# A change to a kernel

A Trainium2 kernel in raw Bass. Each change is traced through the code before it is run; then its result is given, and at the end why.

## The inputs

From the reference program:

~~~python
D_MODEL = 1024
BATCH = 1
SEQ = 512
DEPTH = 2
GRID_W = 64
CTX_LEN = 256
N_MIXERS = 2
N_CONV_LAYERS = (DEPTH + 1) // 2
N_ATTN_LAYERS = DEPTH // 2
CONV_WIDTH = 31
HEAD_DIM = 64
N_HEADS = D_MODEL // HEAD_DIM
N_KV_HEADS = N_HEADS // 4
GQA_GROUP = N_HEADS // N_KV_HEADS
QKV_DIM = (N_HEADS + 2 * N_KV_HEADS) * HEAD_DIM
WINDOW = 128
BLOCK = 128
ROPE_BASE = 10000.0
D_FF = 2816
FFN_CONV_WIDTH = 3
EPS = 1e-6
NEG = -1e30
DEPTH_2 = 1
MIX_WIDTH = D_MODEL
ATTN_HEADS = 6
ATTN_KV_HEADS = 2
ATTN_GROUP = ATTN_HEADS // ATTN_KV_HEADS
ATTN_WIDTH = ATTN_HEADS * HEAD_DIM
ATTN_KV_WIDTH = ATTN_KV_HEADS * HEAD_DIM
BLOCK_Q = 128
N_BUCKETS = 32
MAX_EXACT = N_BUCKETS // 2
MAX_DISTANCE = WINDOW
RWKV_HEADS = 6
RWKV_HEAD_DIM = 64
RWKV_WIDTH = RWKV_HEADS * RWKV_HEAD_DIM
D_DECAY_LORA = 32
D_AAA_LORA = 32
D_MV_LORA = 16
D_GATE_LORA = 64
RWKV_SHIFT_COLS = 3 * RWKV_WIDTH + D_DECAY_LORA + D_AAA_LORA + D_GATE_LORA
MEM_TOKENS = 256
MEM_HEADS = 4
CONV_WIDTH_2 = 3
def setup_inputs(seed=0):
    out = dict(first_inputs(seed))
    for name, value in second_inputs(seed + 1).items():
        if name != "x":
            out[name + "_2"] = value
    return out
def setup_inputs(seed=0):
    import zlib
    import numpy as np
    out = dict(_drawn_inputs(seed))
    spreads = {}
    factors = {'norm1_g': 3.09,
     'conv_b_pw1': 8.0,
     'conv_b_dw': 4.605,
     'conv_ln_g': 2.749,
     'conv_ln_b': 7.936,
     'conv_b_pw2': 4.519,
     'attn_sink': 64.0,
     'ffn_b_dw': 4.151,
     'attn_q_norm_2': 5.678,
     'attn_k_norm_2': 5.225,
     'attn_sinks_2': 41.488,
     'rwkv_w2_2': 8.394,
     'rwkv_k_k_2': 26.946,
     'rwkv_ln_b_2': 33.91,
     'mem_norm_g_2': 6.989,
     'mem_q_norm_2': 8.0,
     'mem_k_norm_2': 8.0,
     'conv_b_2': 11.91,
     'rel_bias_2': 4.381,
     'rwkv_a2_2': 3.026,
     'rwkv_k_a_2': 4.545,
     'rwkv_ln_w_2': 6.387,
     'ffn_norm_g_2': 2.743}
    for name, (base, spread) in spreads.items():
        noise = np.random.default_rng([zlib.crc32(name.encode()), seed]).standard_normal(out[name].shape)
        drawn = base * np.exp(spread * noise) if base else spread * noise
        out[name] = jnp.asarray(drawn.astype(out[name].dtype))
    for name, factor in factors.items():
        out[name] = (out[name] * factor).astype(out[name].dtype)
    return out
~~~

## The kernel

This version passes the check below. Parts that the changes do not touch are left out, as marked.

~~~python
from contextlib import ExitStack
import concourse.bass as bass
from concourse import mybir
import numpy as np
P = 128
D = 1024
KD = D // P
SEQ = 512
CTX = 256
TOK = SEQ + CTX
DFF = 2816
FT = DFF // P
HALF = FT // 2
HD = 64
# ... lines 15 to 18 left out
PT_RING = 3
# ... lines 20 to 32 left out
def done(n):
    return n + LEAD
# ... lines 35 to 58 left out
Q0, ROWS_OF, _q = {}, {}, 0
ROWS_AT = []
for _name, _chunks, _rows in STREAMS:
    Q0[_name], ROWS_OF[_name] = _q, _rows
# ... lines 63 to 68 left out
SHIFTED_AT = 7
NORMS = ["n10", "ln", "n20", "n11", "n21"]
NN = {s: i for i, s in enumerate(NORMS)}
def constants():
    eye = np.eye(P, dtype=np.float32)
# ... lines 74 to 84 stand in the diff
        low[d, d] = low[d, d + HD] = 1.0
        high[d + HD, d] = high[d + HD, d + HD] = 1.0
    n_freq = HD // 4
    inv = np.float32(10000.0) ** (-np.arange(n_freq, dtype=np.float32) / np.float32(n_freq))
    pos = np.arange(SEQ)
# ... lines 90 to 99 stand in the diff
    tri = np.concatenate([upto, strict], 1)
    sb, tb = s % HD, np.arange(HD)[None]
    blocks = np.concatenate([(sb < tb).astype(np.float32), np.repeat((s < HD).astype(np.float32), HD, 1)], 1)
    mask = np.concatenate([blocks, upto, strict, upto], 1)
    levels = [(sb == tb).astype(np.float32)]
    for e in range(LEVELS):
        b = 1 << e
        levels.append(((sb // (2 * b) == tb // (2 * b)) & (sb // b % 2 == 0) & (tb // b % 2 == 1)).astype(np.float32))
    second = np.concatenate([low, high, anti, tri, mask] + levels, 1)
    j = np.arange(384)
    dist = 255 - j
    inside = (dist >= 0) & (dist < 128)
    dd = np.clip(dist, 0, 127)
# ... lines 113 to 120 left out
class Program:
    def __init__(self, nc, ctx, A):
# ... lines 123 to 129 left out
        def at(name, offset, shape, dt=F32):
            return nc.alloc_sbuf_tensor_at(name, [P] + shape, dt, offset=offset)
# ... lines 132 to 173 left out
        r_s = region(8 * TOK * 4)
        self.r_s = r_s
        assert self.top <= nc.sbuf_usable_end, (self.top, nc.sbuf_usable_end)
        ln = TOK * 4
# ... lines 178 to 182 left out
        self.gate = at("gate", r_s + 6 * ln, [2, TOK])
        self.mod_t = at("mod_t", r_s + 6 * ln, [2, P])
# ... lines 185 to 200 left out
        ada_s = at("ada_s", r_s, [2, KD, 256])
# ... lines 202 to 207 left out
        assert r_pc + (2 + PT_RING) * TOK * 4 <= r_g + KD * self.vw * 4
        self.cv = at("cv", r_g + KD * self.vw * 4, [KD, TOK])
        o = r_g
        def nxt(name, shape, dt=F32):
            nonlocal o
# ... lines 213 to 219 stand in the diff
        self.k_lo = nxt("k_lo", [4, TOK], F32R)
# ... lines 221 to 230 stand in the diff
        assert o <= r_s + 8 * ln
        o = r_s
        self.p2 = nxt("p2", [3, 264])
        self.pt2 = nxt("pt2", [2, 2 * 6 * P])
        assert o <= r_s + 16 * 1024
        o = r_s + 16 * 1024
        self.bias_lo = nxt("bias_lo", [6, 2 * P], F32R)
        k2_lo = [nxt("k2_lo0", [SEQ], F32R), at("k2_lo1", self.mod_rows_at, [SEQ], F32R)]
        self.k2_lo = k2_lo
        assert o <= r_s + 8 * ln
        o = r_g
        self.k2_hi = nxt("k2_hi", [2, SEQ], F32R)
        self.fr2 = nxt("fr2", [2 * P], F32R)
# ... lines 244 to 288 left out
        self.at = at
        self.ps = ctx.enter_context(nc.psum_tensor("ps", [P, 4096], F32))
    def sem(self, name, counting=True):
        return self.ctx.enter_context(self.nc.semaphore(name))
    def pair(self, n, lo=0, hi=TOK):
        return self.ps[:, n * 1024 + lo:n * 1024 + hi]
# ... lines 295 to 312 left out
def build_in(nc, ctx, A, out, stop):
    M = Program(nc, ctx, A)
    sem = M.sem
# ... lines 316 to 324 left out
    s_kf = sem("s_kf", False)
# ... lines 326 to 329 left out
    tile_done = sem("tile_done")
    evac = sem("evac")
    ada_used = sem("ada_used")
# ... lines 333 to 337 left out
    mod_t = sem("mod_t")
# ... lines 339 to 341 left out
    stat_ready = sem("stat_ready")
# ... lines 343 to 348 left out
    half_tile = sem("half_tile")
    half_h = sem("half_h")
    half_stat = sem("half_stat")
    half_sd = sem("half_sd")
    half_rt = sem("half_rt")
    half_back = sem("half_back")
# ... lines 355 to 368 left out
    pe_taps = sem("pe_taps")
    ln_sd = sem("ln_sd")
    ln_rt = sem("ln_rt")
    ln_back = sem("ln_back")
    mu_ready = sem("mu_ready")
    mid_ready = sem("mid_ready")
    taps_ready = sem("taps_ready")
    silu_ready = sem("silu_ready")
    prod_ready = sem("prod_ready")
    ghi_ready = sem("ghi_ready")
# ... lines 379 to 384 stand in the diff
    att_s = sem("att_s")
    att_m = sem("att_m")
    att_p = sem("att_p")
    att_n = sem("att_n")
    att_t = sem("att_t")
    att_ea = sem("att_ea")
    att_ed = sem("att_ed")
    att_o = sem("att_o")
    att_h = sem("att_h")
    att_x = sem("att_x")
    fr_ready = sem("fr_ready")
    q_sum = sem("q_sum")
    q_hi = sem("q_hi")
    q_lo = sem("q_lo")
    k_lo = sem("k_lo")
# ... lines 400 to 432 left out
    def load_stream(sp, name):
        K, q0 = ROWS_OF[name], Q0[name]
# ... lines 435 to 449 left out
        for i in range(4 * full, n):
            if name == "qkv" and i == 2:
                sp.wait_ge(tile_done, done(Q0["qkv"]))
                sp.dma_start(M.kf[:, :], A["k_first"]).then_inc(s_kf, 16)
# ... lines 454 to 456 left out
    def low_stream(pool, name, first=0, last=None):
        K, q0 = ROWS_OF[name], Q0[name]
        n, full = N_CHUNKS[name], N_CHUNKS[name] // 4
        def one(it, u):
            slot = (q0 + u) % 2
            pool.wait_ge(hi_ready, done(q0 + 4 * it + u + 1))
            pool.tensor_tensor(M.w_lo[:, slot, 0:K * P], M.raw[:, slot, 0:K * P],
                               M.w_hi[:, slot, 0:K * P].bitcast(F32), ALU.subtract).then_inc(lo_ready, 1)
# ... lines 465 to 477 left out
    def low_rest(pool, name):
        K, q0 = ROWS_OF[name], Q0[name]
        for it, u in peeled_chunks(pool, N_CHUNKS[name]):
# ... lines 481 to 484 left out
            pool.tensor_tensor(M.w_lo[:, slot, 0:K * P], M.raw[:, slot, 0:K * P],
                               M.w_hi[:, slot, 0:K * P].bitcast(F32), ALU.subtract).then_inc(lo_ready, 1)
    def high(act, name, it, u):
        q0 = Q0[name]
        if isinstance(it, int):
# ... lines 490 to 492 left out
            K = ROWS_AT[q]
        else:
            K = ROWS_OF[name]
        slot = (q0 + u) % 2
        act.wait_ge(s_raw[slot], raw_count(q0, it, u + 2))
        act.wait_ge(tile_done, done(q0 + 4 * it + u + 1))
        act.activation(M.w_hi[:, slot, 0:K * P], M.raw[:, slot, 0:K * P], ACT.Copy).then_inc(hi_ready, 1)
# ... lines 500 to 504 left out
    LAT, BOTH, MEM = [(0, SEQ)], [(0, SEQ), (SEQ, CTX)], [(SEQ, CTX)]
# ... lines 506 to 510 left out
    def tile_products(pe, name, u, t0, tn, k, at=None, ends=None):
        K, q0 = ROWS_OF[name], Q0[name]
        slot, pair = (q0 + u) % 2, PW1_PAIR[u] if name == "pw1" else (q0 + u) % 4
# ... lines 514 to 516 left out
        at = t0 if at is None else at
        o = M.pair(pair, at, at + tn)
        first, last = ends or (k == 0, k == K - 1)
# ... lines 520 to 522 left out
    def chunk_start(pe, name, it, u):
        q0 = Q0[name]
# ... lines 525 to 527 left out
        else:
            pe.wait_ge(evac, done(q0 + 4 * it + u - 3))
    def products(pe, name, it, u, segs, from_g=0):
        chunk_start(pe, name, it, u)
        for n, (t0, tn) in enumerate(segs):
# ... lines 533 to 536 left out
        mm.then_inc(tile_done, 1)
    LAG = 3
    def first_two(pe, name, segs, norm, between=None):
        for step in range(KD + LAG):
            for u, k in ((0, step), (1, step - LAG)):
# ... lines 542 to 551 left out
                if k == KD - 1:
                    mm.then_inc(tile_done, 1)
# ... lines 554 to 556 left out
    def first_two_halves(pe, name, norm, count):
        i, ni = NN[norm], SPLIT.index(norm)
        for part, (t0, t1) in enumerate(PARTS[norm][:count]):
            for step in range(KD + HALF_LAG):
                if part == 0 and step == 0:
                    half_sums(pe, norm, 1)
                if part == 0 and step == 2:
                    half_roots(pe, norm, 1)
                for u, k in ((0, step), (1, step - HALF_LAG)):
                    if not 0 <= k < KD:
                        continue
                    if k == 0 and part == 0:
                        chunk_start(pe, name, 0, u)
                    if u == 0 and part == 0:
                        pe.wait_ge(half_x, done(8 * ni + k + 1))
                    elif u == 0:
                        pe.wait_ge(x_ready, done(8 * i + k + 1))
                    mm = tile_products(pe, name, u, t0, t1 - t0, k)
                    if k == KD - 1 and part == count - 1:
                        mm.then_inc(tile_done, 1)
    def last_two_halves(pe, name):
        norm = EARLY[name]
        at = {"pw2": (2, 7), "down01": (0, 5), "wo": (0, 5)}[name]
        for m, part in ((6, 0), (7, 0), (6, 1), (7, 1)):
# ... lines 581 to 589 left out
            mm.then_inc(tile_done if part else half_tile, 1)
# ... lines 591 to 602 left out
    def first_two_down(pe, name, segs, from_g):
        for u, ks in ((0, range(0, HALF - 1)), (1, range(0, 5)), (0, (HALF - 1,)), (1, range(5, HALF))):
# ... lines 605 to 611 left out
            if ks[-1] == HALF - 1:
                mm.then_inc(tile_done, 1)
# ... lines 614 to 663 left out
    def ada_load(sp, n):
        layer, column = (0, ADA_FIRST + n) if n < 12 else (1, n - 12) if n < 36 else (0, ADA_FIRST + 12 + n - 36)
        sp.wait_ge(ada_used, done(ADA_FIRST + n - 3))
        sp.dma_start(M.ada_ring[n % 4], ada_src[:, layer, :, column * 256:(column + 1) * 256])\
            .then_inc(s_ring[n % 4], 16)
    def pw1_sp(sp):
# ... lines 670 to 678 left out
        def pair(n):
            for t in (2 * n, 2 * n + 1):
                if t < REST:
                    ada_load(sp, t)
# ... lines 683 to 685 left out
        sp.wait_ge(ada_used, done(ADA_FIRST))
# ... lines 687 to 722 left out
    def start_act(act):
        for k in range(KD):
            act.wait_ge(start_t, done(k + 1))
            act.activation(M.h[:, k, :], M.pair(k % 3), ACT.Copy).then_inc(start_c, 1)
        for n, bank in enumerate(PRM_BANKS):
# ... lines 728 to 736 left out
    mod_dram = nc.dram_tensor("mod_scratch", (2, 2 * 6 * D), F32, kind="Internal").ap()
# ... lines 738 to 740 left out
    def ada_products(pe, weights, n):
# ... lines 742 to 744 left out
        at = mods_at(g) + n % 4 // 2 * P
# ... lines 746 to 750 left out
        mm.then_inc(ada_used, 2)
    def ada_pe(pe):
# ... lines 753 to 762 left out
        mm.then_inc(mod_t, 1)
# ... lines 764 to 773 left out
    def group_act(act, g, layer, column):
# ... lines 775 to 777 left out
        rows_ = M.mod_rows[:, g % 4 * 256:(g % 4 + 1) * 256]
# ... lines 779 to 782 left out
        at = layer * 6 * D + column
        dst = mod_dram[:, at:at + 1024].rearrange("s (j q c) -> s q j c", j=2, q=4)
# ... lines 785 to 803 left out
    def pw1_pe(pe):
# ... lines 805 to 810 left out
        first, second, third = pairs_of(0)
# ... lines 812 to 875 left out
    mem_t = sem("mem_t")
# ... lines 877 to 879 left out
        i, pair, w = NN[name], norm_pair(name), NORM_W[name]
        pe.wait_ge(evac, done(NORM_Q[name]))
        pe.wait_ge(sq_used, done(7 * i + 7))
        for t0, tn in (BOTH if w == TOK else LAT):
# ... lines 884 to 894 left out
        t0, t1 = PARTS[norm][part]
# ... lines 896 to 906 left out
    def square_act(act, name, n):
        before = sums_before(name)
        t0, t1 = piece_cols(name, n)
# ... lines 910 to 923 left out
        dst = M.n_sq[:, n % 2, t0:t1] if n else M.n_t[:, 0, t0:t1]
# ... lines 925 to 928 left out
        t0, t1 = piece_cols(name, n)
# ... lines 930 to 934 left out
        t0, t1 = PARTS[norm][part]
# ... lines 936 to 944 left out
        t0, t1 = PARTS[norm][part]
        return M.gate[0:(t1 - t0) // P, which, SEQ + part * P:SEQ + (part + 1) * P]
    def half_root_act(act, norm, part):
        t0, t1 = PARTS[norm][part]
# ... lines 949 to 956 left out
        t0, t1 = PARTS[norm][part]
        nb = (t1 - t0) // P
        at = part_cols(norm, part)[0]
# ... lines 960 to 969 left out
        t0, t1 = PARTS[norm][0]
# ... lines 971 to 974 left out
        t0, t1 = PARTS[norm][0]
# ... lines 976 to 985 left out
        t0, t1 = PARTS[norm][0]
# ... lines 987 to 991 left out
        t0, t1 = PARTS[norm][0]
# ... lines 993 to 996 left out
        t0, t1 = PARTS[norm][1]
        return M.n_t[:, 1, t0:t1]
    def rest_tile(norm, k):
        t0, t1 = PARTS[norm][1]
# ... lines 1001 to 1006 left out
        t0, t1 = PARTS[norm][1]
# ... lines 1008 to 1014 left out
    def rest_pool(pool, norm):
        t0, t1 = PARTS[norm][1]
        ni = SPLIT.index(norm)
        def low(k):
# ... lines 1019 to 1099 left out
            self.high, self.x, self.sq, self.sum = (sem(f"{name}_{x}") for x in ("high", "x", "sq", "sum"))
# ... lines 1101 to 1105 left out
    mix_stat, mix_t, mix_sd = sem("mix_stat"), sem("mix_t"), sem("mix_sd")
    ffn2_stat, ffn2_sd = sem("ffn2_stat"), sem("ffn2_sd")
    scaled = sem("scaled")
    def parts_act(act, X, k):
        t0, t1 = X.cols
# ... lines 1111 to 1122 left out
        for n, g in enumerate(X.squares):
            dst = M.n_sq if k else M.n_t
# ... lines 1125 to 1127 left out
        t0, t1 = X.cols
# ... lines 1129 to 1184 left out
    def norm_act(act, name):
        i, pair, w = NN[name], norm_pair(name), NORM_W[name]
# ... lines 1187 to 1202 left out
        for k in range(KD):
# ... lines 1204 to 1209 left out
            dst = M.n_y[:, k % 2, :]
# ... lines 1211 to 1215 left out
    def norm_dve(dve, name):
        i, pair, w = NN[name], norm_pair(name), NORM_W[name]
# ... lines 1218 to 1228 left out
        def low(k):
# ... lines 1230 to 1238 left out
    def prime(eng, sems):
        for s_ in sems:
            eng.drain().then_inc(s_, LEAD)
# ... lines 1242 to 1251 left out
    out_t = sem("out_t")
# ... lines 1253 to 1257 left out
    def finish_pe(pe):
        pe.wait_ge(h_ready, done(H[h_count[order[-1]]]))
        pe.wait_ge(evac, done(q_end))
        pe.wait_ge(x_ready, done(8 * sum(st in NN for st in order)))
        for t in range(SEQ // P):
            for k in range(KD):
                mm = pe.transpose(M.pair(t, k * P, (k + 1) * P), M.h[:, k, t * P:(t + 1) * P], ident)
            mm.then_inc(out_t, 1)
    def finish_dve(dve):
        for t in range(SEQ // P):
            dve.wait_ge(out_t, done(t + 1))
# ... lines 1269 to 1274 left out
    M.rows_out_t = rows_out
# ... lines 1276 to 1282 left out
    def pw1_dve(dve):
        q0 = Q0["pw1"]
        cw = COL["conv_w_dw"]
        def gated(j):
            dve.wait_ge(tile_done, done(q0 + 2 * j + 2))
# ... lines 1288 to 1295 left out
        for j in range(8):
            dve.wait_ge(v_ready, done(j + 1))
            dve.wait_ge(pe_taps, done(j + 1))
# ... lines 1299 to 1313 left out
            dve.tensor_tensor(M.pair(j % 2), M.pc[:, j % 2, :], M.pair(j % 2), ALU.add).then_inc(tap_done, 1)
    SUMS = POOL_TAPS - 1
    def tap_act(act, j, n):
# ... lines 1317 to 1323 left out
        dst = M.pt[:, m % PT_RING, :] if n else M.pc[:, j % 2, :]
        tap = PE_TAPS + n
        c = COL["conv_w_dw"] + tap * 8 + j
        for t0, t1, at in ((0, SEQ, VLAT), (SEQ, TOK, VCTX)):
# ... lines 1328 to 1330 left out
    def sum_pool(pool, j, n):
# ... lines 1332 to 1336 left out
        pool.tensor_tensor(acc, acc, M.pt[:, m % PT_RING, :], ALU.add).then_inc(pool_tap, 1)
    def pw1_act(act):
        groups = 0
        def sigmoid(j):
            act.wait_ge(tile_done, done(Q0["pw1"] + 2 * j + 1))
# ... lines 1342 to 1376 left out
    def copy_conv(act, j):
        pair = j % 2
# ... lines 1379 to 1381 left out
        act.drain().then_inc(evac, 2)
    def mean_pe(pe):
        pair = Q0["pw2"] % 4
        pe.wait_ge(evac, done(Q0["pw2"] - 4))
# ... lines 1386 to 1390 left out
        mm.then_inc(mu_ready, 1)
# ... lines 1392 to 1395 left out
    def ln_pe(pe):
        i = NN["ln"]
        pe.wait_ge(evac, done(NORM_Q["ln"]))
        for k in range(KD):
# ... lines 1400 to 1403 left out
            mm.then_inc(sq_used if k < KD - 1 else stat_ready, 1)
# ... lines 1405 to 1408 left out
        mm.then_inc(ln_back, 1)
# ... lines 1410 to 1417 left out
    def ln_root_act(act):
        act.wait_ge(stat_ready, done(NN["ln"] + 1))
        act.activation(ln_row(1), ln_rows(), ACT.Sqrt, scale=1.0 / D, bias=M.one[0:6, 0:1]).then_inc(ln_sd, 1)
    def ln_root_dve(dve):
        dve.wait_ge(ln_sd, done(1))
        dve.reciprocal(ln_row(0), ln_row(1)).then_inc(ln_rt, 1)
        dve.wait_ge(ln_back, done(1))
    def diag_pool(pool, j):
        if j >= 2:
            pool.wait_ge(pe_taps, done(j - 1))
# ... lines 1428 to 1449 left out
    def mean_dve(dve):
        pair = Q0["pw2"] % 4
        dve.wait_ge(mu_ready, done(1))
        for k in range(KD):
            dve.scalar_tensor_tensor(out=M.cv[:, k, :], in0=M.pair(pair), scalar=-1.0 / D, in1=M.cv[:, k, :],
                                     op0=ALU.mult, op1=ALU.add).then_inc(cv_cent, 1)
    def pw2_act(act):
        q0 = Q0["pw2"]
# ... lines 1458 to 1463 left out
        def piece(n):
            m, part = PIECES[n]
            if part:
                act.wait_ge(tile_done, done(q0 + m + 1))
            else:
                act.wait_ge(half_tile, done(m - 5))
            gains(m, [(part, BOTH[part])])
        for m in range(6):
            high(act, "pw2", m // 4, m % 4)
            act.wait_ge(tile_done, done(q0 + m + 1))
# ... lines 1474 to 1477 left out
    def pw2_dve(dve):
        q0 = Q0["pw2"]
        def piece(n):
# ... lines 1481 to 1484 left out
            if part:
                ins.then_inc(evac, 1)
            dve.drain().then_inc(h_ready if part else half_h, 1)
        for m in range(6):
            dve.wait_ge(f_res, done(m + 1))
            dve.tensor_tensor(M.h[:, m, :], M.pair((q0 + m) % 4), M.h[:, m, :], ALU.add).then_inc(evac, 1)
# ... lines 1491 to 1501 left out
    def up_act(act, b, hf, w):
        name = f"up{b}{hf}"
        q0, g0 = Q0[name], HALF * (2 * b + hf)
        zero_tap = SHIFTS[b].index(0)
        for i in range(2 * HALF):
# ... lines 1507 to 1513 left out
            if b == 2:
                act.wait_ge(scaled, done(g + (1 - 4 * HALF)))
            else:
                act.wait_ge(tile_done, done(q0 + 4 * it + u + 1))
# ... lines 1518 to 1526 left out
            act.activation(g_hi[:, bass.ds(j, 1), 0:w], M.pair(pb, 0, w), ACT.Copy).then_inc(ghi_ready, 1)
    def up_dve(dve, b, hf, w):
        name = f"up{b}{hf}"
        q0, g0 = Q0[name], HALF * (2 * b + hf)
        segs = [(0, SEQ)] + ([(SEQ, TOK)] if w == TOK else [])
        g_hi, g_lo = (M.g2_hi, M.g2_lo) if b == 2 else (M.g_hi, M.g_lo)
        for it, u in chunks(dve, 2 * HALF):
            if b == 2:
                o = M.pair((q0 + u) % 4, 0, w)
                dve.wait_ge(tile_done, done(q0 + 4 * it + u + 1))
                ins = dve.tensor_tensor(o, o, M.rt[:, :], ALU.mult)
                if u % 2:
                    ins.then_inc(scaled, 1)
# ... lines 1540 to 1561 left out
            dve.tensor_tensor(g_lo[:, bass.ds(j, 1), 0:w], M.pair(pb, 0, w),
                              g_hi[:, bass.ds(j, 1), 0:w].bitcast(F32), ALU.subtract).then_inc(g_ready, 1)
            dve.drain().then_inc(evac, 2)
# ... lines 1565 to 1574 left out
    def piece_dve(dve, name, n, gain):
        m, part = PIECES[n]
        norm, q0 = EARLY[name], Q0[name]
        t0, t1 = PARTS[norm][part]
        a, b = part_cols(norm, part)
        if part:
            dve.wait_ge(tile_done, done(q0 + m + 1))
        else:
            dve.wait_ge(half_tile, done(2 * SPLIT.index(norm) + m - 5))
        o = M.h[:, m, t0:t1]
        dve.scalar_tensor_tensor(out=o, in0=M.pair((q0 + m) % 4, a, b), scalar=gain, in1=o, op0=ALU.mult, op1=ALU.add)
        if part:
            dve.drain().then_inc(evac, 1)
        dve.drain().then_inc(h_ready if part else half_h, 1)
    def down_dve(dve, b, hf, w):
        name = f"down{b}{hf}"
        q0 = Q0[name]
# ... lines 1592 to 1594 left out
        for m in range(8):
# ... lines 1596 to 1598 left out
            dve.wait_ge(tile_done, done(q0 + m + 1))
# ... lines 1600 to 1607 left out
            dve.drain().then_inc(evac, 1)
# ... lines 1609 to 1612 left out
        def __init__(self, scores, nk, parts, place, at=0, sink=None):
# ... lines 1614 to 1621 left out
    class Attention:
        def __init__(self, groups, p, pt, before):
# ... lines 1624 to 1638 left out
            self.last = [max(u for u, n in enumerate(self.group_of) if n == g) for g in range(len(groups))]
        def after_all(self):
            return (self.u0 + len(self.units), self.g0 + len(self.groups), self.t0 + len(self.pieces),
                    self.ea0 + self.brought_a[-1], self.ed0 + self.brought_d[-1])
        def groups_at(self, u, lag):
# ... lines 1644 to 1650 stand in the diff
            if u >= 2:
                pe.wait_ge(att_p, done(X.u0 + u - 1))
            for off, n, lhs, rhs, first in x.scores:
                mm = pe.matmul(M.pair(u % 2, off, off + n), lhs, rhs, start=first, stop=True, skip_group_check=True)
            mm.then_inc(att_s, 1)
        def turn(u):
            x = X.units[u]
            pe.wait_ge(att_n, done(X.u0 + u + 1))
            for m, (k0, nk, _) in enumerate(x.parts):
                j = X.piece[u] + m
                if j >= 3:
                    eng, count = X.pieces[j - 3]
                    if eng == "A":
                        pe.wait_ge(att_ea, done(X.ea0 + count))
                    else:
                        pe.wait_ge(att_ed, done(X.ed0 + count))
                for k in range(0, nk, P):
                    mm = pe.transpose(M.ps[:, X.turn_ps(j) + k:X.turn_ps(j) + k + P],
                                      X.p[:, u % 3, k0 + k:k0 + k + P], ident)
                mm.then_inc(att_t, 1)
        def values(g, quarter):
            grp, e = X.groups[g], X.last[g]
            if quarter == 0:
                pe.wait_ge(att_ea, done(X.ea0 + X.brought_a[e]))
                pe.wait_ge(att_ed, done(X.ed0 + X.brought_d[e]))
                if g:
                    pe.wait_ge(att_x, done(X.g0 + g))
            todo = list(grp.products(X.pt[:, g % 2, :]))
            for o, v, rhs, first, last in todo[quarter * len(todo) // 4:(quarter + 1) * len(todo) // 4]:
                mm = pe.matmul(o, v, rhs, start=first, stop=last, skip_group_check=True)
            if quarter == 3:
# ... lines 1682 to 1687 stand in the diff
            if 0 <= u - TURN < n_u:
                turn(u - TURN)
            for quarter in range(4):
                for g in X.groups_at(u, VALUES + quarter):
                    values(g, quarter)
    def bring_out(eng, copy, X, u, which, turned, brought):
        x, g = X.units[u], X.group_of[u]
        for m, (k0, nk, by) in enumerate(x.parts):
# ... lines 1696 to 1699 left out
            if g >= 2:
                eng.wait_ge(att_o, done(X.g0 + g - 1))
            at = X.turn_ps(j)
            copy(x.place(X.pt[:, g % 2, :])[:, k0 // P:(k0 + nk) // P, :],
                 M.ps[:, at:at + nk].rearrange("p (t k) -> p t k", k=P)).then_inc(brought, 1)
    def att_dve(dve, X):
        n_u = len(X.units)
        def negated(u):
            x, b = X.units[u], u % 4
            dve.wait_ge(att_s, done(X.u0 + u + 1))
            dve.tensor_reduce(M.sm_max[:, b:b + 1], M.pair(u % 2, x.at, x.at + x.nk), AX.X, ALU.max)
            dve.drain()
            if x.sink:
                dve.tensor_scalar(M.sm_neg[:, b:b + 1], M.sm_max[:, b:b + 1], -SCALE, x.sink[1], ALU.mult, ALU.min)\
                    .then_inc(att_m, 1)
            else:
                dve.tensor_scalar(M.sm_neg[:, b:b + 1], M.sm_max[:, b:b + 1], -SCALE, None, ALU.mult).then_inc(att_m, 1)
        def inverse(u):
            x, b = X.units[u], u % 4
            dve.wait_ge(att_p, done(X.u0 + u + 1))
# ... lines 1720 to 1725 left out
            dve.tensor_scalar(p, p, M.sm_rd[:, b:b + 1], None, ALU.mult).then_inc(att_n, 1)
        def low(g):
            grp = X.groups[g]
            dve.wait_ge(att_h, done(X.g0 + g + 1))
            dve.tensor_tensor(grp.lo, grp.acc, grp.hi.bitcast(F32), ALU.subtract).then_inc(att_x, 1)
# ... lines 1731 to 1739 left out
    def att_act(act, X):
        n_u = len(X.units)
        def exps(u):
            x, b = X.units[u], u % 4
            act.wait_ge(att_m, done(X.u0 + u + 1))
            if u >= 3:
                act.wait_ge(att_t, done(X.t0 + X.turned[u - 3]))
# ... lines 1747 to 1750 left out
            act.drain().then_inc(att_p, 1)
        def copy(dst, src):
            return act.activation(dst, src, ACT.Copy)
        def high_part(g):
            grp = X.groups[g]
            act.wait_ge(att_o, done(X.g0 + g + 1))
            act.activation(grp.hi, grp.acc, ACT.Copy).then_inc(att_h, 1)
        for u in range(n_u + LOW):
            if u < n_u:
                exps(u)
            if 0 <= u - OUT_A < n_u:
# ... lines 1762 to 1816 stand in the diff
                products(pe, "qkv", n // 4, n % 4, qkv_segs(n // 4, n % 4))
            if n == 2:
# ... lines 1819 to 1826 stand in the diff
            dve.wait_ge(q_hi, done(n + 1))
# ... lines 1828 to 1882 stand in the diff
        out_ = []
        for g in range(4):
            for i in range(4):
                lo, hi = max(i - 1, 0), min(i + 1, 3)
# ... lines 1887 to 1889 left out
                for r in range(4):
# ... lines 1891 to 1893 left out
                    scores = [(at, nb, q, M.k_hi[:, g, lo * P:(hi + 1) * P], True),
                              (at, nb, q, M.k_lo[:, g, lo * P:(hi + 1) * P], False)]
# ... lines 1896 to 1904 left out
                def products(pt, g=g, tiles=list(range(lo, hi + 1)) + [4, 5]):
                    pt4 = pt.rearrange("p (t r k) -> p t r k", r=4, k=P)
                    for n, t in enumerate(tiles):
                        for a in (0, 1):
                            yield (M.ps[a * HD:(a + 1) * HD, OUT_BANK * 512:OUT_BANK * 512 + 2 * P]
                                   .rearrange("p (c k) -> p c k", c=2),
                                   M.vt[:, t, g * HD:(g + 1) * HD], pt4[:, n, a::2, :], n == 0, n == len(tiles) - 1)
                t_ = slice(i * P, (i + 1) * P)
                out_.append(Group(heads, products,
                                  M.ps[:, OUT_BANK * 512:OUT_BANK * 512 + 2 * P].rearrange("p (c k) -> p c k", c=2),
                                  M.x_hi[:, 2 * g:2 * g + 2, t_], M.x_lo[:, 2 * g:2 * g + 2, t_]))
        return out_
# ... lines 1917 to 1927 stand in the diff
        q0 = Q0["wo"]
        def piece(n):
            m = PIECES[n][0]
            piece_dve(dve, "wo", n, M.mods[:, 48 + 16 + m, 0:1])
        for m in range(6):
            dve.wait_ge(tile_done, done(q0 + m + 1))
            o = M.h[:, m, 0:SEQ]
            dve.scalar_tensor_tensor(out=o, in0=M.pair((q0 + m) % 4, 0, SEQ), scalar=M.mods[:, 48 + 16 + m, 0:1],
                                     in1=o, op0=ALU.mult, op1=ALU.add).then_inc(evac, 1)
# ... lines 1937 to 1972 left out
    T_S = Steps("step_t", [f"head{i}" for i in (6, 7, 0, 1, 2, 3, 4, 5)] + ["mkd", "rr", "kd", "vt", "mv", "bias"]
                + ["ss"] + [f"z{n}" for n in N4] + [f"a{c}" for c in C3]
                + ["g0", "cum0", "cum1", "nrm0", "bonus0", "nrm1", "g1", "cum2", "bonus1", "nrm2", "g2", "bonus2"]
                + [x for n in N4 for x in tensor_steps(n)] + ["x0a3", "ua3", "x0b3", "ub3", "y3", "yt3"])
    S_S = Steps("step_s", ["fr", "sq6", "rms6", "sq7", "rms7", "sq0", "rms0", "sq1", "rms1", "sq2", "qhi0", "rms2", "sq3",
                           "qhi1", "rms3", "sq4", "qhi2", "os7", "rms4", "sq5", "os8", "rms5", "qhi4", "os9", "qhi5",
                           "mkhi", "os10", "os11", "rr", "os12", "khi", "vt", "os13", "mv", "os14", "os15", "bhi",
                           "os16", "low"]
                + [f"sig{n}" for n in N4] + [f"a{c}" for c in C3] + ["rt", "g0", "cend0", "exp0", "cend1", "exp1", "g1", "cend2",
                                                                   "exp2", "g2", "zero", "ez"]
                + [x for n in N4 for x in scalar_steps(n)] + ["x0a3", "ua3", "x0b3", "ub3", "sd3", "yt3", "hi3"])
    V_S = Steps("step_v", ["fr", "head6", "head7", "head0", "head1", "qlo0", "head2", "qlo1", "head3", "qlo2", "y7", "head4",
                           "y8", "head5", "qlo4", "y9", "qlo5", "y10", "mklo", "y11", "y12", "y13", "klo", "y14",
                           "y15", "y16", "blo"] + [f"z{n}" for n in N4]
                + ["rk0", "roots", "rk1", "kn0", "bonus0", "abc0", "rk2", "kn1", "bonus1", "abc1", "kn2", "bonus2", "abc2"]
                + ["ezs"]
                + [x for n in N4 for x in vector_steps(n)] + ["lo2", "var3", "yn3", "y33", "lo3"])
# ... lines 1990 to 2000 left out
    def tables_act(act):
        act.wait_ge(tile_done, done(Q0["mem_kv"]))
# ... lines 2003 to 2015 left out
    def mem_turn_pe(pe, k):
# ... lines 2017 to 2021 left out
        mm.then_inc(mem_t, 1)
# ... lines 2023 to 2033 left out
    def head_square(act, j):
        i = HEADS[j]
        x, w, _, _ = head_tile(i)
        act.wait_ge(evac, done(Q0["w_in"] + i + 1 if i < 6 else Q0["mem_kv"] + i - 5))
# ... lines 2038 to 2062 left out
        V_S.mark(dve.scalar_tensor_tensor(out=x if i in (3, 6, 7) else odd(r, w), in0=x, scalar=M.col(gain),
                                          in1=odd(r, w), op0=ALU.mult, op1=ALU.mult), f"head{i}")
# ... lines 2065 to 2084 left out
        q0 = Q0["w_in"]
# ... lines 2086 to 2184 left out
    def w_in_dve(dve):
        q0 = Q0["w_in"]
# ... lines 2187 to 2189 left out
        for u in range(4):
            dve.wait_ge(tile_done, done(Q0["mem_kv"] + u + 1))
            dve.tensor_tensor(M.mkv[:, u, :], M.pair((Q0["mem_kv"] + u) % 4, SEQ, TOK), M.rm[:, :], ALU.mult)\
                .then_inc(evac, 1)
        mix_stats_dve(dve)
        def add_previous(p):
            c = W_IN_ORDER[p]
            S_S.after(dve, f"os{p}")
            dve.scalar_tensor_tensor(out=M.pj[:, c, 1:SEQ], in0=M.pair((q0 + p) % 4, 0, SEQ - 1),
                                     scalar=M.col("rwkv_mu_2", c - 5), in1=M.pj[:, c, 1:SEQ], op0=ALU.mult, op1=ALU.add)\
                .then_inc(evac, 1)
        for p in range(17):
            dve.wait_ge(tile_done, done(q0 + p + 1))
            o = M.pair((q0 + p) % 4, 0, SEQ)
            if p < SHIFTED_AT:
                dve.tensor_tensor(M.pj[:, W_IN_ORDER[p], :], o, M.rt0[:, :], ALU.mult).then_inc(evac, 1)
# ... lines 2206 to 2242 left out
    def groups2():
        out_ = []
        for i in range(4):
# ... lines 2246 to 2259 left out
            def products(pt, tiles=list(range(lo, i + 1))):
                pt4 = pt.rearrange("p (t r k) -> p t r k", r=6, k=P)
                for g in (0, 1):
                    for n, t in enumerate(tiles):
                        for a in (0, 1):
                            first = 3 * g + (g + a) % 2
# ... lines 2266 to 2274 left out
        for hh in range(4):
            rows_ = slice(HD * (hh % 2), HD * (hh % 2) + HD)
# ... lines 2277 to 2349 left out
    def rw_pre_act(act):
# ... lines 2351 to 2361 left out
        def gate(c):
# ... lines 2363 to 2395 left out
    def rw_pre_pe(pe):
# ... lines 2397 to 2412 left out
        def gate(c):
# ... lines 2414 to 2458 left out
        at = (6 + hh % 2) * 512 + (hh // 2) * HD
        return M.ps[:, at:at + HD]
    def bank(b, n=384, at=0):
# ... lines 2462 to 2635 left out
        for half in (0, 1):
# ... lines 2637 to 2643 left out
    def w_out_part(pe, u_, ks):
# ... lines 2645 to 2648 left out
        if ks == LATE:
            mm.then_inc(tile_done, 1)
# ... lines 2651 to 2703 left out
        for half in (0, 1):
# ... lines 2705 to 2797 left out
    def w_out_dve(dve):
        q0 = Q0["w_out"]
# ... lines 2800 to 2803 left out
        for m in range(8):
# ... lines 2805 to 2807 left out
            dve.wait_ge(tile_done, done(q0 + m + 1))
            o = M.h[:, m, 0:SEQ]
            dve.tensor_tensor(o, M.pair((q0 + m) % 4, 0, SEQ), o, ALU.add).then_inc(evac, 1)
# ... lines 2811 to 2813 left out
    M.n_param_dma = count_param_dmas()
# ... lines 2815 to 2827 left out
    def _(pool):
        prime(pool, [rest_t, P_S.sem, lo_ready, zero_ready, diag_ready, pool_tap, tap_prod])
# ... lines 2830 to 2860 left out
            if name == "pw1":
                pw1_pool(pool)
            elif name != "pw2":
                low_stream(pool, name)
    @block.scalar
# ... lines 2866 to 2872 stand in the diff
        start_act(act)
        for st in order:
            if st == "final":
                tables_act(act)
            if st == "ffn2_norm":
# ... lines 2878 to 2890 left out
            if st == "pw1":
                pw1_act(act)
                act.wait_ge(mod_ready, done(2))
            if st == "pw2":
                pw2_act(act)
# ... lines 2896 to 2902 stand in the diff
            if st in ("ffn0", "ffn1", "ffn2"):
                b, w = int(st[3]), TOK if st == "ffn0" else SEQ
                for hf in (0, 1):
                    up_act(act, b, hf, w)
# ... lines 2907 to 2913 stand in the diff
                mean_pe(pe)
                ln_pe(pe)
            if st == "n10":
                ada_pe(pe)
            elif st in NN and st != "ln" and st not in SPLIT:
# ... lines 2919 to 2921 left out
            if st == "mixers":
                pe.wait_ge(evac, done(Q0["w_out"]))
                S_S.after(pe, "mv")
                V_S.after(pe, "blo")
                att_pe(pe, ATT2)
# ... lines 2927 to 2930 left out
            if st == "pw1":
                pw1_pe(pe)
            if st == "pw2":
                stream_pe(pe, "pw2", lambda it, u: BOTH, norm="ln")
# ... lines 2935 to 2941 stand in the diff
                stream_pe(pe, "wo", lambda it, u: LAT)
            if st in ("ffn0", "ffn1", "ffn2"):
                b, segs = int(st[3]), BOTH if st == "ffn0" else LAT
                for hf in (0, 1):
# ... lines 2946 to 2949 left out
                    else:
                        stream_pe(pe, f"down{b}{hf}", lambda it, u: segs, from_g=HALF * (2 * b + hf + 1))
        finish_pe(pe)
    @block.vector
# ... lines 2954 to 2960 stand in the diff
            if st == "ln":
                mean_dve(dve)
            if st in NN and st not in SPLIT:
                norm_dve(dve, st)
# ... lines 2965 to 3014 left out
~~~

## The check

Each version is built for the chip and then run in the instruction-level simulator with its race detector on. The run must end, and the outputs must be finite and agree with the reference within bounds. A version can fail by a data race, a semaphore race, a deadlock, NaN or inf, wrong values, a read of memory that it has not written, or a refusal by the build. The simulator fills memory that was never written with NaN and refuses most reads of bytes that still belong to an earlier tile.

## Change 1, to the kernel above

~~~diff
--- before.py
+++ after.py
@@ -74,11 +74,6 @@
     ones = np.ones((P, P), np.float32)
     head = np.kron(np.eye(2, dtype=np.float32), np.ones((HD, HD), np.float32))
     base = np.concatenate([eye, ones, head], 1)
-    rot = np.zeros((P, P), np.float32)
-    for h in (0, HD):
-        for d in range(HD // 2):
-            rot[h + d + HD // 2, h + d] = -1.0
-            rot[h + d, h + d + HD // 2] = 1.0
     low = np.zeros((P, P), np.float32)
     high = np.zeros((P, P), np.float32)
     for d in range(HD):
@@ -90,10 +85,11 @@
     row, col = (pos // 64).astype(np.float32), (pos % 64).astype(np.float32)
     ang = np.concatenate([row[None] * inv[:, None], col[None] * inv[:, None]], 0).astype(np.float32)
     cos, sin = np.tile(np.cos(ang), (4, 1)), np.tile(np.sin(ang), (4, 1))
+    sin = sin * np.repeat(np.array([-1, 1, 1, -1], np.float32), HD // 2)[:, None]
     q, k = np.arange(P)[:, None], np.arange(P)[None]
     before = np.where(k >= q, 0.0, NEG).astype(np.float32)
     after = np.where(k <= q, 0.0, NEG).astype(np.float32)
-    first = np.concatenate([rot, low, high, cos, sin, before, after], 1)
+    first = np.concatenate([cos, sin, before, after], 1)
     anti = eye[:, ::-1].copy()
     s, t = q, k
     strict, upto = (s < t).astype(np.float32), (s <= t).astype(np.float32)
@@ -213,7 +209,7 @@
             t = at(name, o, shape, dt)
             o += int(np.prod(shape)) * 4
             return t
-        self.kf = nxt("kf", [3 * P + 2 * SEQ + 2 * P])
+        self.kf = nxt("kf", [2 * SEQ + 2 * P])
         self.q2 = nxt("q2", [8, 2, SEQ], F32R)
         r_k = o
         self.k_hi = nxt("k_hi", [4, TOK], F32R)
@@ -221,10 +217,10 @@
         self.fr = nxt("fr", [4 * P], F32R)
         self.nsk = nxt("nsk", [16])
         assert o <= r_g + 2 * HALF * TOK * 4, o - r_g
-        self.v_ = at("v_", r_k + 2 * TOK * 4, [2, TOK])
-        self.k_ = at("k_", r_k + 6 * TOK * 4, [2, TOK])
+        self.v_ = at("v_", r_s + 2 * ln, [2, TOK])
+        self.k_ = at("k_", r_s + 4 * ln, [2, TOK])
         self.vt = at("vt", r_x + KD * TOK * 4, [KD, TOK])[:, 0:6, SEQ:TOK]
-        self.qs = at("qs", r_s, [4, SEQ])
+        self.qs = at("qs", r_s, [2, SEQ])
         o = self.mod_rows_at
         self.p1 = nxt("p1", [3, 648])
         self.pt1 = nxt("pt1", [2, 5 * 4 * P])
@@ -379,6 +375,7 @@
     g_ready = sem("g_ready")
     f_res = sem("f_res")
     rope_r = sem("rope_r")
+    rope_u = sem("rope_u")
     rope_c = sem("rope_c")
     turn_t = sem("turn_t")
     turn_c = sem("turn_c")
@@ -1644,7 +1641,7 @@
             return [g for g, e in enumerate(self.last) if e + lag == u]
         def turn_ps(self, j):
             return (TURN_BANK + j % 3) * 512
-    def att_pe(pe, X):
+    def att_pe(pe, X, first=None):
         n_u = len(X.units)
         def scores(u):
             x = X.units[u]
@@ -1682,6 +1679,8 @@
                 mm.then_inc(att_o, 1)
         scores(0)
         scores(1)
+        if first:
+            first()
         for u in range(n_u + VALUES + 3):
             if u + 2 < n_u:
                 scores(u + 2)
@@ -1762,55 +1761,66 @@
                 bring_out(act, copy, X, u - OUT_A, "A", att_t, att_ea)
             for g in X.groups_at(u, HIGH):
                 high_part(g)
-    kf_rot, kf_low, kf_high = (M.kf[:, i * P:(i + 1) * P] for i in range(3))
-    kf_cos, kf_sin = M.kf[:, 3 * P:3 * P + SEQ], M.kf[:, 3 * P + SEQ:3 * P + 2 * SEQ]
-    kf_mask = 3 * P + 2 * SEQ
+    kf_cos, kf_sin = M.kf[:, 0:SEQ], M.kf[:, SEQ:2 * SEQ]
+    kf_mask = 2 * SEQ
     def qkv_segs(it, u):
         return LAT if not isinstance(it, int) or 4 * it + u < 8 else BOTH
+    QUARTERS = [slice(32 * i, 32 * i + 32) for i in range(4)]
+    def rope_ps(n):
+        return M.pair((Q0["qkv"] + n) % 4, SEQ, 2 * SEQ)
+    def qkv_ps(n, t0=0, t1=SEQ):
+        return M.pair((Q0["qkv"] + n) % 4, t0, t1)
+    def key_rows(g):
+        return slice(HD * (g % 2), HD * (g % 2) + HD)
+    BOTH_ROWS = (slice(0, HD), slice(HD, P))
     def qkv_act(act):
         q0 = Q0["qkv"]
         def split(n):
             act.wait_ge(q_sum, done(n + 1))
             act.activation(M.q2[0:HD, n, 0, :], rope_ps(n)[0:HD, :], ACT.Copy)
             act.activation(M.q2[HD:P, n, 1, :], rope_ps(n)[HD:P, :], ACT.Copy).then_inc(q_hi, 1)
+        def crossed(n):
+            if n >= 2:
+                act.wait_ge(rope_u, done(n - 1))
+            a, b = QUARTERS[0:2]
+            act.activation(M.qs[a, n % 2, :], qkv_ps(n)[b, :], ACT.Copy)
+            act.activation(M.qs[b, n % 2, :], qkv_ps(n)[a, :], ACT.Copy).then_inc(rope_r, 1)
+        def keys_high(g):
+            act.wait_ge(rope_c, done(g // 2 + 1))
+            for half in BOTH_ROWS:
+                ins = act.activation(M.k_hi[half, g, :], M.k_[key_rows(g), g // 2, :], ACT.Copy)
+            ins.then_inc(turn_c, 1)
         for n in range(12):
             high(act, "qkv", n // 4, n % 4)
+            if n == 10:
+                keys_high(2)
+                keys_high(3)
             act.wait_ge(tile_done, done(q0 + n + 1))
-            pr = (q0 + n) % 4
-            if n < 8:
-                if n >= 4:
-                    act.wait_ge(q_sum, done(n - 3))
-                act.activation(M.qs[:, n % 4, :], M.pair(pr, 0, SEQ), ACT.Copy).then_inc(evac, 1)
+            if 8 <= n < 10:
+                act.activation(M.k_[:, n - 8, SEQ:TOK], qkv_ps(n, SEQ, TOK), ACT.Copy)
+            if n < 10:
+                crossed(n)
             else:
-                dst = (M.k_ if n < 10 else M.v_)[:, n % 2, :]
-                act.activation(dst, M.pair(pr), ACT.Copy).then_inc(evac, 1)
+                act.activation(M.v_[:, n % 2, :], qkv_ps(n, 0, TOK), ACT.Copy).then_inc(evac, 1)
             if n == 4:
                 act.wait_ge(s_kf, 16)
                 act.activation(M.fr[:, 0:2 * P], M.kb[:, 0:2 * P], ACT.Copy)
                 act.activation(M.fr[:, 2 * P:4 * P], M.kf[:, kf_mask:kf_mask + 2 * P], ACT.Copy).then_inc(fr_ready, 1)
             if 2 <= n < 10:
                 split(n - 2)
-    def rope_tiles():
-        return [M.qs[:, i % 4, :] for i in range(8)] + [M.k_[:, i, 0:SEQ] for i in range(2)]
-    def rope_ps(n):
-        return M.pair((Q0["qkv"] + n) % 4, SEQ, 2 * SEQ)
+            if n == 9:
+                keys_high(0)
+                keys_high(1)
     def qkv_pe(pe):
-        q0 = Q0["qkv"]
-        def rope_free(n):
-            if n < 8:
-                pe.wait_ge(q_lo, done(n + 1))
-            else:
-                pe.wait_ge(rope_c, done(n - 7))
-        def rotate(n):
-            pe.wait_ge(evac, done(q0 + n + 1))
+        first_two_halves(pe, "qkv", "n11", 1)
+        for n in range(12):
             if n >= 4:
-                rope_free(n - 4)
-            pe.matmul(rope_ps(n), kf_rot, rope_tiles()[n], start=True, stop=True).then_inc(rope_r, 1)
-        first_two_halves(pe, "qkv", "n11", 1)
-        pe.wait_ge(s_kf, 16)
-        for n in range(12):
-            if n >= 8:
-                rope_free(n - 4)
+                if n < 8:
+                    pe.wait_ge(q_lo, done(n - 3))
+                else:
+                    pe.wait_ge(q_lo, done(min(n - 3, 8)))
+            if n >= 12 - 2:
+                pe.wait_ge(evac, done(Q0["qkv"] + n - 1))
             if n == 8:
                 pe.wait_ge(x_ready, done(8 * (NN["n11"] + 1)))
             if n >= 2:
@@ -1819,8 +1829,6 @@
                 pe.wait_ge(half_sd, done(2 * SPLIT.index("n11") + 2))
             if n == 3:
                 pe.wait_ge(rest_r, done(SPLIT.index("n11") + 1))
-            if 1 <= n <= 10:
-                rotate(n - 1)
     def qkv_dve(dve):
         dve.wait_ge(s_kf, 16)
         def low(n):
@@ -1828,55 +1836,42 @@
             dve.tensor_tensor(M.q2[HD:P, n, 0, :], rope_ps(n)[0:HD, :], M.q2[0:HD, n, 0, :].bitcast(F32), ALU.subtract)
             dve.tensor_tensor(M.q2[0:HD, n, 1, :], rope_ps(n)[HD:P, :], M.q2[HD:P, n, 1, :].bitcast(F32),
                               ALU.subtract).then_inc(q_lo, 1)
-        for n, x in enumerate(rope_tiles()):
-            dve.wait_ge(evac, done(Q0["qkv"] + n + 1))
-            dve.tensor_tensor(M.gate[:, n % 2, 0:SEQ], x, kf_cos, ALU.mult)
+        def keys_low(g):
+            dve.wait_ge(turn_c, done(g + 1))
+            rows_ = key_rows(g)
+            for half in BOTH_ROWS:
+                ins = dve.tensor_tensor(M.k_lo[half, g, :], M.k_[rows_, g // 2, :], M.k_hi[rows_, g, :].bitcast(F32),
+                                        ALU.subtract)
+            ins.then_inc(k_lo, 1)
+        for n in range(10):
+            a, b = QUARTERS[2:4]
+            ps = qkv_ps(n)
             dve.wait_ge(rope_r, done(n + 1))
-            dve.tensor_tensor(rope_ps(n), rope_ps(n), kf_sin, ALU.mult)
-            dve.drain()
+            dve.tensor_tensor(M.gate[:, n % 2, 0:SEQ], ps, kf_cos, ALU.mult)
+            dve.tensor_tensor(rope_ps(n)[a, :], ps[b, :], kf_sin[b, :], ALU.mult)
+            dve.tensor_tensor(rope_ps(n)[b, :], ps[a, :], kf_sin[a, :], ALU.mult)
+            dve.tensor_tensor(rope_ps(n)[0:HD, :], M.qs[0:HD, n % 2, :], kf_sin[0:HD, :], ALU.mult).then_inc(rope_u, 1)
+            dve.drain().then_inc(evac, 1)
             if n < 8:
                 dve.tensor_tensor(rope_ps(n), rope_ps(n), M.gate[:, n % 2, 0:SEQ], ALU.add).then_inc(q_sum, 1)
             else:
-                dve.tensor_tensor(x, rope_ps(n), M.gate[:, n % 2, 0:SEQ], ALU.add).then_inc(rope_c, 1)
+                dve.tensor_tensor(M.k_[:, n - 8, 0:SEQ], rope_ps(n), M.gate[:, n % 2, 0:SEQ], ALU.add).then_inc(rope_c, 1)
             if n == 5:
                 dve.tensor_scalar(M.nsk[:, :], M.sinks[:, 0:16], -1.0, None, ALU.mult).then_inc(fr_ready, 1)
             if 1 <= n <= 8:
                 low(n - 1)
-    DUP_PAIR = (0, 1, 0, 1)
-    def prep_pe(pe):
+        for g in range(4):
+            keys_low(g)
+    def values_turned_pe(pe):
         pe.wait_ge(evac, done(Q0["wo"]))
-        pe.wait_ge(q_lo, done(8))
-        def both_halves(g):
-            if g == 0:
-                pe.wait_ge(rope_c, done(2))
-            if g >= 2:
-                pe.wait_ge(k_lo, done(g - 1))
-            for t0, tn in BOTH:
-                mm = pe.matmul(M.pair(DUP_PAIR[g], t0, t0 + tn), (kf_low, kf_high)[g % 2], M.k_[:, g // 2, t0:t0 + tn],
-                               start=True, stop=True)
-            mm.then_inc(turn_t, 1)
-        both_halves(0)
-        both_halves(1)
         for t in range(6):
             for c in range(2):
                 at = 2048 + t * 256 + c * P
                 mm = pe.transpose(M.ps[:, at:at + P], M.v_[:, c, t * P:(t + 1) * P], ident)
         mm.then_inc(turn_t, 1)
-        both_halves(2)
-        both_halves(3)
-    def prep_act(act):
-        for g in range(4):
-            act.wait_ge(turn_t, done(g + 1 + g // 2))
-            act.activation(M.k_hi[:, g, :], M.pair(DUP_PAIR[g]), ACT.Copy).then_inc(turn_c, 1)
-            if g == 1:
-                act.wait_ge(turn_t, done(3))
-                act.activation(M.vt, M.ps[:, 2048:2048 + 1536].rearrange("p (t c) -> p t c", c=256), ACT.Copy)\
-                    .then_inc(turn_c, 1)
-    def prep_dve(dve):
-        for g in range(4):
-            dve.wait_ge(turn_c, done(g + 1 + g // 2))
-            dve.tensor_tensor(M.k_lo[:, g, :], M.pair(DUP_PAIR[g]), M.k_hi[:, g, :].bitcast(F32), ALU.subtract)\
-                .then_inc(k_lo, 1)
+    def values_turned_act(act):
+        act.wait_ge(turn_t, done(1))
+        act.activation(M.vt, M.ps[:, 2048:2048 + 1536].rearrange("p (t c) -> p t c", c=256), ACT.Copy).then_inc(turn_c, 1)
     def groups1():
         eye_r = M.fr[:, 0:P]
         before, after = M.fr[:, 2 * P:3 * P], M.fr[:, 3 * P:4 * P]
@@ -1917,11 +1912,10 @@
     ATT1 = Attention(groups1(), M.p1, M.pt1, (0, 0, 0, 0, 0))
     def attn_pe(pe):
         pe.wait_ge(fr_ready, done(2))
-        pe.wait_ge(turn_c, done(5))
+        pe.wait_ge(q_lo, done(8))
         pe.wait_ge(k_lo, done(4))
-        att_pe(pe, ATT1)
+        att_pe(pe, ATT1, lambda: values_turned_pe(pe))
     def attn_dve(dve):
-        prep_dve(dve)
         dve.wait_ge(fr_ready, done(2))
         att_dve(dve, ATT1)
     def wo_dve(dve):
@@ -2866,7 +2860,7 @@
     def _(act):
         prime(act, [mod_rows, hi_ready, start_c, sc_ready, sq_ready, rms_ready, ln_sd, half_sd, half_y, rest_r, rest_y, y_ready, gate_ready, cv_ready,
                     mid_ready, silu_ready, ghi_ready, f_res, mem_ready, MIX.high, MIX.sq, MEMO.high, MEMO.sq, FFN2.high, FFN2.sq, mix_sd,
-                    ffn2_sd, turn_c, fr_ready, q_hi, att_p, att_ea, att_h, S_S.sem])
+                    ffn2_sd, turn_c, rope_r, fr_ready, q_hi, att_p, att_ea, att_h, S_S.sem])
         rows_load(act)
         ada_first_load(act, range(ADA_BY_ACT))
         act.wait_ge(zero_ready, done(1))
@@ -2896,7 +2890,7 @@
             if st == "qkv":
                 qkv_act(act)
             if st == "attn":
-                prep_act(act)
+                values_turned_act(act)
                 att_act(act, ATT1)
             if st == "wo":
                 plain_high(act, "wo")
@@ -2907,7 +2901,7 @@
                     plain_high(act, f"down{b}{hf}")
     @block.tensor
     def _(pe):
-        prime(pe, [ln_back, half_tile, half_stat, half_back, pe_taps, mod_t, tile_done, ada_used, start_t, stat_ready, mu_ready, mem_t, out_t, mix_stat, ffn2_stat, rope_r, turn_t, att_s, att_t, att_o, T_S.sem])
+        prime(pe, [ln_back, half_tile, half_stat, half_back, pe_taps, mod_t, tile_done, ada_used, start_t, stat_ready, mu_ready, mem_t, out_t, mix_stat, ffn2_stat, turn_t, att_s, att_t, att_o, T_S.sem])
         start_pe(pe)
         for st in order:
             if st == "ln":
@@ -2935,7 +2929,6 @@
             if st == "qkv":
                 qkv_pe(pe)
             if st == "attn":
-                prep_pe(pe)
                 attn_pe(pe)
             if st == "wo":
                 pe.wait_ge(att_x, done(16))
@@ -2954,7 +2947,7 @@
     def _(dve):
         prime(dve, [ln_rt, half_h, half_rt, half_t, half_x, sq_used, evac, mod_ready, rstd_ready, t_ready, x_ready, h_ready, v_ready, tap_done, cv_cent,
                     taps_ready, prod_ready, g_ready, out_c, MIX.x, MIX.sum, MEMO.x, MEMO.sum, FFN2.x, FFN2.sum,
-                    mix_t, scaled, rope_c, q_sum, q_lo, k_lo, att_m, att_n, att_ed, att_x, V_S.sem])
+                    mix_t, scaled, rope_u, rope_c, q_sum, q_lo, k_lo, att_m, att_n, att_ed, att_x, V_S.sem])
         dve.wait_ge(start_c, done(3 + KD))
         dve.drain().then_inc(h_ready, 8)
         for st in order:
~~~

### Trace

1. Diff, in order.
   - Constants: `rot` goes; `sin` gets signs [-1,1,1,-1] per 32 rows; `first` becomes cos, sin, before, after (1280 columns).
   - `kf` shrinks to 1280 words. `v_` moves to r_s+2·ln, `k_` to r_s+4·ln, and `qs` becomes [2, SEQ].
   - New semaphore `rope_u`.
   - `att_pe` takes a callback, run after `scores(0)` and `scores(1)`.
   - `qkv_act`, `qkv_pe` and `qkv_dve` are rewritten: rotation by partition-shifted copies; `evac` from DVE for n<10 and from ACT for n=10, 11; keys split on ACT and DVE.
   - `prep_*` becomes `values_turned_*`; `attn_pe` waits change.
   - Prime lists: `rope_r` to ACT, `rope_u` to DVE.

2. Is the rotation the same mathematically? Old: out[h+d] = -x[h+d+32], out[h+d+32] = x[h+d], each times sin. `ang` has 32 rows and is tiled four times, so sin is equal in every quarter.
   - Rows 0-63: `qs[0:32]` = x[32:64] with sign -1, `qs[32:64]` = x[0:32] with +1.
   - Rows 64-95: ps[96:128]·kf_sin[96:128], sign -1. Rows 96-127: ps[64:96]·kf_sin[64:96], sign +1.
   
   All four agree. `k_first` is 512+512+256 = 1280 wide, matching `kf`, and `kf_mask = 1024` reaches the masks.

3. Operand legality. Each new DVE multiply has one PSUM input (`ps`) and one SBUF input, or two SBUF inputs both starting at partition 0. The Trainium skill warns that a second PSUM input reads as zeros, and of two SBUF inputs in different quadrants; `keys_low` takes `k_` and `k_hi` both at `rows_`, so neither applies. Only the output shifts partition, as in the retained `low`. Outputs into PSUM are fp32.

4. Space. ln = 3072. `qs` fills r_s to +4096, `v_` +6144 to +12288, `k_` +12288 to +18432, and `gate` starts at +18432. No overlap. `k_hi` no longer holds `v_` beneath it, as it must not now that it is written while values arrive.
   Could norm scratch in r_s still be live? `k_` is first written by ACT at n=8 after `tile_done`; PE issued chunk 8 only after `x_ready` of all of n11. `qs` is a subset of its old bytes.

5. ACT/DVE order, first trip n=0: ACT waits `tile_done`, copies both quarters, increments `rope_r`. DVE waits `s_kf`, then `rope_r` 1, multiplies, increments `rope_u`, drains into `evac`, adds, increments `q_sum`. The add reads `rope_ps` and `gate` only after the drain. At n=2, `crossed` waits `rope_u` done(1) before reusing slot 0, which is DVE's read at n=0.

6. PSUM reuse, middle trip n=8. Pair of 8 is that of 4. Products write columns 0:768, including the `rope_ps(4)` bank. PE waits `q_lo` done(5), which is `low(4)`, itself after `split(4)`. `chunk_start` waits `evac` for chunk 4. Columns 512:768 are copied to `k_` by ACT before `crossed(8)` increments `rope_r`, so DVE overwrites that bank afterwards; the Trainium skill gives ScalarE a strict FIFO. Chunks 10 and 11 wait `q_lo` 7 and 8, covering `rope_ps(6)` and `rope_ps(7)`.

7. Can the removed `rotate` order matter for n11's statistics in PSUM? PE waits `rest_r` at n=3, formerly ahead of `rotate(2)`. DVE now writes `rope_ps(2)` via `rope_r` 3. `rest_r` is primed on ACT, and the fully printed `qkv_act` never increments it, while chunk 4 needs it; hence ACT's increments precede `qkv_act`, and therefore `rope_r`. The bank itself is in lines left out, but the order holds anyway.

8. Two engines raise `evac`. Could ACT's increment for chunk 10 come before DVE's for 9 and satisfy a wait early? ACT at n=10 first runs `keys_high(2)`, which waits `rope_c` done(2); DVE gives that at n=9 after its tenth `evac`. So the count rises in chunk order. PE's waits q0+9 and q0+10 are met by DVE increments only.

9. Same-engine dependency on `k_`: ACT writes columns SEQ:TOK at n=8 and reads them in `keys_high(0)`. Between lies `rope_r` 9 to DVE, then `rope_c` 1 back to ACT. DVE writes columns 0:SEQ and reads them in `keys_low` after `turn_c`, which follows `rope_c`. Both loops pass through a completion.

10. Deadlock. DVE's `low(n-1)` needs `split(n-1)` at ACT's n+1, which needs chunk n+1; PE there needs `q_lo` n-2, that is `low(n-3)`, from DVE's n-2. At the tail, chunk 10 needs `low(6)` and `evac` of 8; chunk 11 needs `low(7)` and `evac` of 9; `split(7)` runs at ACT's n=9, needing chunk 9 only. No cycle.

11. Attention start. `scores(0)` and `scores(1)` now run before `evac` done(Q0["wo"]). They write pairs 0 and 1. `k_lo` 4 comes from `turn_c` 4, before ACT's copies of chunks 10 and 11. Would values still lie in pairs 0 or 1? The stream table is left out; the printed stages give pw1 16, pw2 8, and two of (22+8), i.e. 84, so qkv starts at pair 0: keys in 0 and 1, values in 2 and 3. This agrees with the removed code, which put key duplication in pairs 0, 1 on the same footing. Pairs 0 and 1 were last read before `rope_c` 2. The transposes go to columns 2048-3583 and wait for `evac` of both value chunks.

12. The removed `turn_c` done(5) wait guarded `vt`. Who orders `turn(0)`, which may reuse those banks, after ACT's read? `values_turned_act` precedes `att_act`; `exps(0)` drains into `att_p`, DVE's `inverse` waits it and gives `att_n`, and `turn(0)` waits `att_n`. `values` follows `turn` through `att_ea` and `att_ed`, so `vt` is written by then. `turn_t` done(1) matches its single increment. `vt` overwrites x_lo columns whose qkv reads are complete.

13. `fr_ready`: ACT's at n=4 precedes `rope_r` 6, hence DVE's at n=5. `rope_r` and `rope_u` are primed by their own incrementing engines.

14. Weighing: no fault is established. The riskiest access is the early scores into pairs 0 and 1, closed by `pe.wait_ge(k_lo, done(4))` together with the pair numbering; the remaining doubt is that numbering and other hidden users of r_s. The forecast is a pass.

Verdict before the run: it passes the check (chance of passing: 82 in 100).

### Result

The version passed the check. It also gave the right result on a Trainium2 chip.

## Why change 1 passed

A near version failed with a data race:

~~~text
PsumBankConflict: PSUM bank conflict (core 0): Activation READ(ps) and the earlier DVE READ(ps) both use PSUM bank 0, partitions 32-63, and nothing orders them: the earlier instruction is DVE instruction #725 and engine Activation is only synchronized with DVE instructions through #724.
Prior Instruction I-17913 : DVE TensorTensor wait:S[tile_done]>=93 out=[dt.float32@gate_87_set:[[1536, 128], [1, 512]]] in=[dt.float32@ps_set:[[4096, 128], [1, 512]], dt.float32@kf_107_set:[[1280, 128], [1, 512]]] op=AluOpType.mult 
[cut]
~~~

From that version to this one:

~~~diff
--- before.py
+++ after.py
@@ -377,5 +377,4 @@
     rope_r = sem("rope_r")
     rope_u = sem("rope_u")
-    k_ctx = sem("k_ctx")
     rope_c = sem("rope_c")
     turn_t = sem("turn_t")
@@ -1799,5 +1798,5 @@
             act.wait_ge(tile_done, done(q0 + n + 1))
             if 8 <= n < 10:
-                act.activation(M.k_[:, n - 8, SEQ:TOK], qkv_ps(n, SEQ, TOK), ACT.Copy).then_inc(k_ctx, 1)
+                act.activation(M.k_[:, n - 8, SEQ:TOK], qkv_ps(n, SEQ, TOK), ACT.Copy)
             if n < 10:
                 crossed(n)
@@ -1848,12 +1847,9 @@
             a, b = QUARTERS[2:4]
             ps = qkv_ps(n)
-            dve.wait_ge(tile_done, done(Q0["qkv"] + n + 1))
+            dve.wait_ge(rope_r, done(n + 1))
             dve.tensor_tensor(M.gate[:, n % 2, 0:SEQ], ps, kf_cos, ALU.mult)
             dve.tensor_tensor(rope_ps(n)[a, :], ps[b, :], kf_sin[b, :], ALU.mult)
             dve.tensor_tensor(rope_ps(n)[b, :], ps[a, :], kf_sin[a, :], ALU.mult)
-            dve.wait_ge(rope_r, done(n + 1))
             dve.tensor_tensor(rope_ps(n)[0:HD, :], M.qs[0:HD, n % 2, :], kf_sin[0:HD, :], ALU.mult).then_inc(rope_u, 1)
-            if n >= 8:
-                dve.wait_ge(k_ctx, done(n - 7))
             dve.drain().then_inc(evac, 1)
             if n < 8:
@@ -2865,5 +2861,5 @@
         prime(act, [mod_rows, hi_ready, start_c, sc_ready, sq_ready, rms_ready, ln_sd, half_sd, half_y, rest_r, rest_y, y_ready, gate_ready, cv_ready,
                     mid_ready, silu_ready, ghi_ready, f_res, mem_ready, MIX.high, MIX.sq, MEMO.high, MEMO.sq, FFN2.high, FFN2.sq, mix_sd,
-                    ffn2_sd, turn_c, rope_r, k_ctx, fr_ready, q_hi, att_p, att_ea, att_h, S_S.sem])
+                    ffn2_sd, turn_c, rope_r, fr_ready, q_hi, att_p, att_ea, att_h, S_S.sem])
         rows_load(act)
         ada_first_load(act, range(ADA_BY_ACT))
~~~

The risky place is the start of each rotation. ACT's `crossed(n)` reads partitions 32-63 and then 0-31 of `qkv_ps(n)`, while DVE's cosine multiply reads all 128 partitions of that same bank. In the passing version `dve.wait_ge(rope_r, done(n + 1))` stands before that multiply, and `rope_r` is raised by the second copy in `crossed`, so ACT has left the bank before DVE enters it.

The near version started DVE on `tile_done` and put the `rope_r` wait only before the multiply that reads `qs`. That protected the data in `qs` but not the bank. Its message shows this pair: DVE #725 waits `tile_done>=93`, reads `ps` and `kf` and writes `gate`, which is the cosine multiply. The Activation read at bank 0, partitions 32-63, is likely the first copy in `crossed`, probably at n = 0.

The rule comes from the message and agrees with the Trainium skill's PSUM page: two engines on one bank and quadrant collide, reads against reads included. There ScalarE and VectorE reads raised the error on trn2. No chip run of the near version is shown.

The earlier wait also covers ACT's copy of columns 512:768 at n = 8 and 9, which ACT issues before `crossed(n)`, ahead of DVE's writes to that bank.

The trace in hindsight. The forecast was right. One clause of step 11 is false: the removed code did not put key duplication in pairs 0 and 1 "on the same footing", because `prep_pe` first waited for `evac` done(Q0["wo"]), the values included, so it says nothing about where the values lie. The step's conclusion does not rest on that clause. Step 5 gave the deciding order, "DVE waits `s_kf`, then `rope_r` 1, multiplies", and step 6 used it for the columns 512:768. Neither asked whether two reads of one bank need an order, so the line was traced while the risk it removes went unnamed. Step 14 named the early scores as riskiest, a different place.

Steps 4, 7, 11 and 12 lean on left-out lines. Step 11 formed the stream total 16 + 8 + 60 = 84 without the table; the near version's bank 0 at `tile_done>=93` fits it but does not prove it, since `LEAD` is not printed. The pass settles the doubts over pair numbering and hidden users of r_s for this run.

To carry over. When a rotation moves from a matmul to copies by ACT and multiplies by DVE, check that the two engines' reads of one PSUM bank and quadrant are ordered as well, since a wait placed only before the copied data is used leaves the shared bank unguarded.
